# A change to a kernel

A Trainium2 kernel in Tile for eight cores. Each change is traced through the code before it is run; then its result is given, and at the end why.

## The inputs

From the reference program:

~~~python
D_MODEL = 1024
BATCH = 1
SEQ = 512
DEPTH = 1
CHUNK = 64
SUB_CHUNK = 16
HG_DK = 128
HG_HEADS = D_MODEL // HG_DK
HG_DV = D_MODEL // HG_HEADS
HG_FD = HG_HEADS * HG_DK
HG_DI = HG_HEADS * HG_DV
LB_TAIL_LOGIT = 2.0
GM_BLOCK = 128
GM_WIDTH = D_MODEL
GM_GROUPS = 8
GM_CG = GM_WIDTH // GM_GROUPS
D_FF = -(-8 * D_MODEL // (3 * 256)) * 256
IN_WIDTH = 2 * HG_FD + 2 * HG_DI + 2 * GM_WIDTH + 2 * D_MODEL
IN_SPLITS = (HG_FD, 2 * HG_FD, 2 * HG_FD + HG_DI, 2 * HG_FD + 2 * HG_DI,
             2 * HG_FD + 2 * HG_DI + GM_WIDTH, 2 * HG_FD + 2 * HG_DI + 2 * GM_WIDTH,
             2 * HG_FD + 2 * HG_DI + 2 * GM_WIDTH + D_MODEL)
DEEPNORM_ALPHA = (2.0 * DEPTH) ** 0.25
DEEPNORM_BETA = (8.0 * DEPTH) ** -0.25
LN_EPS = 1e-5
RMS_EPS = 1e-6
kernel_name = "hybrid_hgrn2_gmlp_deepnorm_adaln_block"
_first_inputs = setup_float32
_narrow_inputs = setup_float32
~~~

The reference program's inputs, by name, type and shape, before any split over the cores:

~~~text
x: bfloat16 [1, 512, 1024]
c: bfloat16 [1, 1024]
w_ada: bfloat16 [1, 1024, 6144]
b_ada: bfloat16 [1, 6144]
w_in: bfloat16 [1, 1024, 8192]
b_gate: bfloat16 [1, 2, 1024]
hgrn_lb_logits: bfloat16 [2, 1024]
hgrn_norm_w: bfloat16 [1, 128]
w_proj_a: bfloat16 [1, 1024, 1024]
gmlp_ln_w: bfloat16 [1, 1024]
gmlp_ln_b: bfloat16 [1, 1024]
gmlp_ws: bfloat16 [1, 8, 128, 128]
gmlp_bs: bfloat16 [1, 8, 128]
w_proj_b: bfloat16 [1, 1024, 1024]
w_out: bfloat16 [1, 1024, 1024]
ln1_w: bfloat16 [1, 1024]
ln1_b: bfloat16 [1, 1024]
w_ffn_in: bfloat16 [1, 1024, 5632]
w_ffn_out: bfloat16 [1, 2816, 1024]
ln2_w: bfloat16 [1, 1024]
ln2_b: bfloat16 [1, 1024]
~~~

## The kernel

This version passes the check below.

~~~python
from concourse import mybir
import concourse.bass as bass
from concourse.masks import make_identity
BF = mybir.dt.bfloat16
F32 = mybir.dt.float32
OP = mybir.AluOpType
AF = mybir.ActivationFunctionType
ET = mybir.EngineType
AXES = ("core_a", "core_b", "hbm")
GROUPS = [list(range(8))]
ALPHA = 2.0 ** 0.25
LN_EPS = 1e-5
RMS_EPS = 1e-6
LN_HALF = -0.6931471805599453
def input_shard_spec():
    return {
        "x": (None, AXES, None),
        "c": (None, AXES),
        "w_ada": (None, AXES, None),
        "w_ffn_out": (None, AXES, None),
        "w_proj_a": (None, None, AXES),
        "w_proj_b": (None, None, AXES),
        "gmlp_ws": (None, AXES, None, None),
        "gmlp_bs": (None, AXES, None),
        "b_gate": (None, None, AXES),
        "hgrn_lb_logits": (None, AXES),
        "gmlp_ln_w": (None, AXES),
        "gmlp_ln_b": (None, AXES),
    }
def kernel(tc, ins, outs):
    nc = tc.nc
    out = outs[0]
    V, S, G, T = nc.vector, nc.scalar, nc.gpsimd, nc.tensor
    D = nc.sync
    KORD = [0, 4, 1, 5, 2, 6, 3, 7]
    with tc.sbuf_pool(name="sb", bufs=1) as sb, tc.psum_pool(name="ps", bufs=1) as pp:
        TAGS = {"uT": "B", "hu": "B", "h1": "R1", "sf": "R1", "hn": "R2", "lf": "R2", "cu": "R3", "hA": "R3", "yA": "R1", "kv": "K4", "gt": "K4", "grow": "R4", "g2row": "R4"}
        def t(shape, dt, name):
            if name in TAGS:
                return sb.tile(shape, dt, name=name, tag=TAGS[name], bufs=1)
            return sb.tile(shape, dt, name=name)
        def bank(tag, bufs, dt=F32, n=512):
            return pp.tile([128, n], dt, name=tag, tag=tag, bufs=bufs)
        def zb():
            return bank("z", 3)
        def tb_(dt=F32):
            return bank("t", 2, dt, 512 if dt == F32 else 1024)
        def hb():
            return bank("h", 2)
        def sbk():
            return bank("s", 1)
        def after(dma, what, why):
            tc.add_manual_dep(dma.ins, what.ins.name,
                              mybir.DependencyInfo(mybir.DependencyClass.Sync, mybir.DependencyReason.DATA),
                              reason=why)
            return dma
        mp0a = t([128, 8, 16], F32, "mp0a")
        mva = t([128, 8, 16], F32, "mva")
        mp2a = t([128, 8, 24], F32, "mp2a")
        xg = t([128, 2, 8, 256], BF, "xg")
        ogall = t([128, 2, 8, 256], BF, "ogall")
        gmall = t([128, 2, 8, 256], BF, "gmall")
        tr = t([128, 8, 64], BF, "tr")
        hg = t([128, 2, 8, 256], BF, "hg")
        fr = t([128, 2, 8, 256], BF, "fr")
        fin = t([128, 2, 8, 256], BF, "fin")
        dests = [mp0a, mva, mp2a, xg, ogall, gmall, tr, hg, fr, fin]
        with tc.collective(replica_groups=GROUPS, shared_outs=[d[:] for d in dests], sems=17) as cc, \
                tc.manual_schedule(engines={ET.PE, ET.Activation, ET.DVE, ET.Pool, ET.SP}):
            sems = list(cc.sems)
            gates = t([128, 64], F32, "gates")
            ngate = [0]
            def gate():
                ngate[0] += 1
                return G.memset(gates[:, ngate[0]:ngate[0] + 1], 0.0)
            def send(dst, src, kind="gather"):
                r = sems.pop()
                kw = dict(repeat="R p f -> S p R f") if kind == "gather" else dict(rearrange="R p S f -> S p R f")
                inc = cc.remote_dma_broadcast_einops(dst, src, remote_sem=r, **kw)
                cc.wait_inc(r, inc, acquire=[dst])
            lnh = t([128, 1], F32, "lnh")
            V.memset(lnh[:], LN_HALF)
            dum = t([128, 4], F32, "dum")
            S.activation(dum[:, 0:1], lnh[:], AF.Sigmoid)
            xr = t([128, 512], BF, "xr")
            D.dma_start(out=xr[:], in_=ins["x"][0, :, :].rearrange("t (h d) -> h t d", h=2))
            cc_ = t([128, 1], BF, "cc_")
            D.dma_start(out=cc_[:], in_=ins["c"][0, :].rearrange("(p o) -> p o", o=1))
            wada = t([128, 6144], BF, "wada")
            D.dma_start(out=wada[:, 0:2048], in_=ins["w_ada"][0, :, 0:2048])
            pid = D.partition_id()
            win = ins["w_in"][0, :, :].rearrange("(k p) n -> p k n", p=128)
            w = {}
            def load_sec(name, s):
                w[name] = t([128, 8, 128], BF, "w_" + name)
                return D.dma_start(out=w[name][:], in_=win[:, :, bass.ds(pid * 128 + s * 1024, 128)])
            load_sec("f", 1)
            load_sec("q", 0)
            vec = t([56, 128], BF, "vec")
            D.dma_start(out=vec[0:48, :], in_=ins["b_ada"][0, :].rearrange("(k p) -> k p", p=128))
            D.dma_start(out=vec[48:50, :], in_=ins["b_gate"][0, :, :])
            D.dma_start(out=vec[50:52, :], in_=ins["hgrn_lb_logits"][:, :])
            D.dma_start(out=vec[52:53, :], in_=ins["hgrn_norm_w"][:, :])
            D.dma_start(out=vec[53:54, :], in_=ins["gmlp_ln_w"][:, :])
            idf = t([128, 128], F32, "idf")
            make_identity(nc, idf[:])
            mhalf = t([128, 4], F32, "mhalf")
            G.memset(mhalf[:], -0.5)
            fold = t([128, 2, 64], F32, "fold")
            for h in range(2):
                V.tensor_tensor(fold[:, h, :], idf[:, 0:64], idf[:, 64:128], OP.add)
            V.tensor_scalar(fold[:], fold[:], 1.0 / 1024.0, None, OP.mult)
            foldm = fold[:].rearrange("p a b -> p (a b)")
            def pe_warm(n, alloc=tb_):
                pw_ = alloc()
                for _ in range(n):
                    T.matmul(pw_[:], idb[:], warm[:], start=True, stop=True)
            def bn_parts(bsts, nm):
                mv = t([128, 2], F32, nm + "mv")
                V.bn_aggr(mv[:], bsts)
                V.scalar_tensor_tensor(mv[:, 1:2], mv[:, 0:1], mv[:, 0:1], mv[:, 1:2], OP.mult, OP.add)
                return mv[:]
            def fold_stats(parts, nm, fm=None):
                ps = tb_()
                fm = foldm if fm is None else fm
                for i, p in enumerate(parts):
                    T.matmul(ps[:, 0:2], fm, p, start=i == 0, stop=i == len(parts) - 1)
                var = t([128, 1], F32, nm + "var")
                V.tensor_scalar(var[:], ps[:, 0:1], ps[:, 0:1], ps[:, 1:2], OP.mult, OP.subtract)
                V.tensor_scalar(var[:], var[:], -1.0, LN_EPS, OP.mult, OP.add)
                rs = t([128, 1], F32, nm + "rs")
                G.tensor_tensor(rs[:], var[:], mhalf[:, 0:1], OP.pow)
                return ps[:, 0:1], rs[:]
            junk = t([128, 512], BF, "junk")
            junkd = t([128, 512], BF, "junkd")
            def transpose_send(xn, m, r, dst, nm):
                hx = t([128, 512], BF, nm + "x")
                xs = t([128, 512], BF, nm + "s")
                for j in range(2):
                    sl = slice(j * 256, (j + 1) * 256)
                    V.tensor_scalar(hx[:, sl], xn[:, sl], m, r, OP.subtract, OP.mult)
                pts = []
                for j in range(2):
                    pt = tb_(BF)
                    for b in range(2):
                        T.transpose(pt[:, b * 128:(b + 1) * 128], hx[:, (2 * j + b) * 128:(2 * j + b + 1) * 128], idb[:])
                    pts.append(pt)
                V.tensor_copy(xs[:, 0:256], pts[0][:, 0:256])
                send(dst[:, 0, :, :], xs[:, 0:256])
                S.copy(xs[:, 256:512], pts[1][:, 0:256])
                send(dst[:, 1, :, :], xs[:, 256:512])
            def modulate(g, sc, sh, u):
                for kp in range(8):
                    k = KORD[kp]
                    o = u[:, kp, :].rearrange("p (r t) -> p r t", r=8)
                    i = g[:, kp // 4, :, (kp % 4) * 64:(kp % 4) * 64 + 64]
                    if kp in (2, 6):
                        S.activation(o, i, AF.Identity, scale=sc[:, k:k + 1], bias=sh[:, k:k + 1])
                    else:
                        V.tensor_scalar(o, i, sc[:, k:k + 1], sh[:, k:k + 1], OP.mult, OP.add)
            mod = t([128, 48], F32, "mod")
            def mod_send(lo, hi, dst, nm, part=None, alloc=tb_):
                n = hi - lo
                pm = alloc()
                for j in range(lo, hi):
                    T.matmul(pm[:, j - lo:j - lo + 1], wada[:, j * 128:(j + 1) * 128], cond[:], start=True, stop=True)
                if dst is None:
                    V.tensor_copy(part, pm[:, 0:n])
                else:
                    part = t([128, n], F32, nm)
                    cp = (V.tensor_copy if lo == 0 else S.copy)(part[:], pm[:, 0:n])
                    send(dst[:], part[:])
                    return cp
            def mod_fin(lo, hi, src):
                V.tensor_reduce(mod[:, lo:hi], src.rearrange("p r n -> p n r"), mybir.AxisListType.X, OP.add)
                V.tensor_tensor(mod[:, lo:hi], mod[:, lo:hi], vecT[:, lo:hi], OP.add)
            csig = t([128, 1], F32, "csig")
            idb = t([128, 128], BF, "idb")
            V.tensor_copy(idb[:], idf[:])
            warm = t([128, 512], BF, "warm")
            V.memset(warm[:], 0.0)
            xst = t([128, 2], F32, "xst")
            V.tensor_scalar(junkd[:], xr[:], 1.0, 0.0, OP.mult, OP.add, accum_out=xst[:, 0:1])
            S.activation(junk[:], xr[:], AF.Square, accum_out=xst[:, 1:2])
            S.activation(csig[:], cc_[:], AF.Sigmoid)
            cond = t([128, 1], BF, "cond")
            V.tensor_tensor(cond[:], cc_[:], csig[:], OP.mult)
            m0, r0 = fold_stats([xst[:]], "x")
            mod_send(0, 16, mp0a, "mp0")
            pe_warm(1, hb)
            transpose_send(xr, m0, r0, xg, "x")
            gx = gate()
            pe_warm(4, hb)
            foldq = t([128, 4, 32], F32, "foldq")
            V.tensor_tensor(foldq[:], fold[:, 0, 0:32].unsqueeze(1).to_broadcast([128, 4, 32]),
                            fold[:, 0, 32:64].unsqueeze(1).to_broadcast([128, 4, 32]), OP.add)
            foldqm = t([128, 128], F32, "foldqm")
            V.tensor_scalar(foldqm[:], foldq[:].rearrange("p a b -> p (a b)"), 256.0, None, OP.mult)
            foldqs = foldq[:].rearrange("p a b -> p (a b)")
            ones1 = t([1, 128], BF, "ones1")
            V.memset(ones1[:], 1.0)
            rst = t([128, 256], F32, "rst")
            V.memset(rst[:], 0.0)
            V.memset(rst[:].rearrange("p (b i) -> p b i", i=16)[:, :, 0:1], 1.0)
            rsm = t([128, 256], F32, "rsm")
            V.tensor_scalar(rsm[:], rst[:], -1.0, 1.0, OP.mult, OP.add)
            PP = t([128, 8, 5, 4], F32, "PP")
            V.memset(PP[:], 1.0)
            V.tensor_reduce(mod[:, 0:16], mp0a[:].rearrange("p r n -> p n r"), mybir.AxisListType.X, OP.add)
            vecT = t([128, 54], F32, "vecT")
            pv = tb_(BF)
            T.transpose(pv[:, 0:54], vec[0:54, :], idb[0:54, 0:54])
            V.tensor_copy(vecT[:], pv[:, 0:54])
            V.tensor_scalar(vecT[:, 8:16], vecT[:, 8:16], 1.0, None, OP.add)
            V.tensor_tensor(mod[:, 0:16], mod[:, 0:16], vecT[:, 0:16], OP.add)
            pe_warm(2, hb)
            xq = t([128, 2, 256], BF, "xq")
            after(load_sec("u", 4), gx, "x first")
            wiv = t([128, 8, 256], BF, "wiv")
            D.dma_start(out=wiv[:, :, 0:128], in_=win[:, :, bass.ds(pid * 128 + 2 * 1024, 128)])
            D.dma_start(out=wiv[:, :, 128:256], in_=win[:, :, bass.ds(pid * 128 + 5 * 1024, 128)])
            load_sec("g", 3)
            for a in range(2):
                D.dma_start(out=xq[:, a, :], in_=ins["x"][0, a * 32:a * 32 + 32, :].rearrange("t (q d) -> q t d", q=4))
            ws = t([128, 128], BF, "ws")
            D.dma_start(out=ws[:], in_=ins["gmlp_ws"][0, 0, :, :])
            lnb_b = t([128, 128], BF, "lnb_b")
            D.dma_start(out=lnb_b[:], in_=ins["gmlp_ln_b"][0, :].partition_broadcast(128))
            bs_b = t([1, 128], BF, "bs_b")
            D.dma_start(out=bs_b[:], in_=ins["gmlp_bs"][0, :, :])
            D.dma_start(out=wada[:, 2048:3072], in_=ins["w_ada"][0, :, 2048:3072])
            load_sec("ga", 6)
            load_sec("gb", 7)
            wpa = t([128, 8, 128], BF, "wpa")
            D.dma_start(out=wpa[:], in_=ins["w_proj_a"][0, :, :].rearrange("(k p) n -> p k n", p=128))
            rows = {}
            def load_row(n):
                rows[n] = t([128, 256], BF, n)
                return D.dma_start(out=rows[n][:], in_=ins[n][0, :].rearrange("(q d) -> q d", q=4)
                            .unsqueeze(1).to_broadcast([4, 32, 256]))
            wpb = t([128, 8, 128], BF, "wpb")
            wpv = ins["w_proj_b"][0, :, :].rearrange("(k p) n -> p k n", p=128)
            D.dma_start(out=wpb[:, 0:4, :], in_=wpv[:, 0:4, :])
            mask = t([128, 64], BF, "mask")
            G.memset(mask[:], 1.0)
            G.affine_select(out=mask[:], in_=mask[:], pattern=[[1, 64]], compare_op=OP.is_ge, fill=0.0,
                            base=64, channel_multiplier=-1)
            G.affine_select(out=mask[0:64, :], in_=mask[0:64, :], pattern=[[1, 64]], compare_op=OP.is_ge, fill=0.0,
                            base=0, channel_multiplier=-1)
            kv = t([128, 4, 8, 64], BF, "kv")
            G.memset(kv[:], 0.0)
            sels = {}
            for lo, n in ((16, 24), (40, 48)):
                sels[lo] = t([48, 8, 128], BF, "sel%d" % lo)
                G.tensor_copy(sels[lo][0:n, :, :], idb[0:n, lo:lo + 8].unsqueeze(2).to_broadcast([n, 8, 128]))
            ax = t([128, 2, 256], F32, "ax")
            uT = t([128, 8, 512], BF, "uT")
            modulate(xg, mod[:, 8:16], mod[:, 0:8], uT)
            V.tensor_scalar(vecT[:, 32:40], vecT[:, 32:40], 1.0, None, OP.add)
            lbd = t([128, 1], F32, "lbd")
            V.tensor_tensor(lbd[:], vecT[:, 50:51], vecT[:, 51:52], OP.subtract)
            lb = t([128, 1], F32, "lb")
            S.activation(lb[:], lbd[:], AF.Sigmoid)
            omlb = t([128, 1], F32, "omlb")
            V.tensor_scalar(omlb[:], lb[:], -1.0, 1.0, OP.mult, OP.add)
            nomlb = t([128, 1], F32, "nomlb")
            V.tensor_scalar(nomlb[:], lb[:], 1.0, -1.0, OP.mult, OP.add)
            nwh = t([128, 1], F32, "nwh")
            V.tensor_scalar(nwh[:], vecT[:, 52:53], 0.5, None, OP.mult)
            bgh = t([128, 2], F32, "bgh")
            V.tensor_scalar(bgh[:], vecT[:, 48:50], 0.5, None, OP.mult)
            lnw = vecT[:, 53:54]
            def proj_mm(z, wt, kps):
                for kp in kps:
                    T.matmul(z[:], wt[:, KORD[kp], :], uT[:, kp, :], start=kp == 0, stop=kp == 7)
            def proj(wt):
                z = zb()
                proj_mm(z, wt, range(8))
                return z
            zf = zb()
            zq = zb()
            proj_mm(zf, w["f"], range(0, 4))
            proj_mm(zq, w["q"], range(0, 4))
            proj_mm(zf, w["f"], range(4, 8))
            proj_mm(zq, w["q"], range(4, 8))
            sf = t([128, 512], F32, "sf")
            S.activation(sf[:], zf[:], AF.Sigmoid)
            S.preload_act_table_set("natural_log_exp_and_others")
            HF = [slice(0, 256), slice(256, 512)]
            cu = t([128, 512], F32, "cu")
            lf = t([128, 512], F32, "lf")
            kk = t([128, 512], BF, "kk")
            iL = t([128, 512], BF, "iL")
            thq = t([128, 512], BF, "thq")
            Lt = cu[:].rearrange("p (c i s) -> p c i s", c=8, i=4)[:, :, :, 15]
            def decay(h):
                V.tensor_tensor_scan(cu[:, HF[h]], rst[:], sf[:, HF[h]], 1.0, OP.max, OP.mult)
            V.tensor_scalar(sf[:], sf[:], omlb[:], lb[:], OP.mult, OP.add)
            decay(0)
            V.tensor_scalar(kk[:], sf[:], -1.0, 1.0, OP.mult, OP.add)
            for h in range(2):
                S.activation(lf[:, HF[h]], sf[:, HF[h]], AF.Ln)
            for h in range(2):
                V.tensor_tensor_scan(lf[:, HF[h]], rsm[:], lf[:, HF[h]], 0.0, OP.mult, OP.add)
                S.activation(iL[:, HF[h]], lf[:, HF[h]], AF.Exp, scale=-1.0)
            q = t([128, 512], BF, "q")
            kU = t([128, 512], BF, "kU")
            ql = t([128, 512], BF, "ql")
            qC = t([128, 512], BF, "qC")
            kvd = kv[:].rearrange("p i c (j s) -> p i c j s", j=4)
            def v4(tile, h):
                return tile[:, HF[h]].rearrange("p (c j s) -> p c j s", c=4, j=4)
            def kside(h):
                cs = slice(4 * h, 4 * h + 4)
                for i in range(4):
                    V.tensor_tensor(PP[:, cs, i + 1, 0:i + 1], PP[:, cs, i, 0:i + 1],
                                    Lt[:, cs, i:i + 1].to_broadcast([128, 4, i + 1]), OP.mult)
                    V.tensor_tensor(kvd[:, i, cs, i, :], v4(kk, h)[:, :, i, :], v4(iL, h)[:, :, i, :], OP.mult)
                for j in range(3):
                    G.tensor_tensor(kvd[:, 3, cs, j, :], kvd[:, j, cs, j, :],
                                    PP[:, cs, 3, j:j + 1].to_broadcast([128, 4, 16]), OP.mult)
            def qside(h):
                cs = slice(4 * h, 4 * h + 4)
                for i in (2, 1):
                    for j in range(i):
                        V.tensor_tensor(kvd[:, i, cs, j, :], kvd[:, j, cs, j, :],
                                        PP[:, cs, i, j:j + 1].to_broadcast([128, 4, 16]), OP.mult)
            def qpart(h, which=(0, 1)):
                if which in (0, (0, 1)):
                    V.scalar_tensor_tensor(q[:, HF[h]], thq[:, HF[h]], 1.0, zq[:, HF[h]], OP.add, OP.mult)
                if which in (1, (0, 1)):
                    V.scalar_tensor_tensor(ql[:, HF[h]], q[:, HF[h]], 0.5, cu[:, HF[h]], OP.mult, OP.mult)
            def kUside(h):
                cs = slice(4 * h, 4 * h + 4)
                for j in range(4):
                    G.tensor_tensor(v4(kU, h)[:, :, j, :], kvd[:, j, cs, j, :],
                                    PP[:, cs, 4, j:j + 1].to_broadcast([128, 4, 16]), OP.mult)
            def qCside(h):
                V.tensor_tensor(v4(qC, h), v4(ql, h),
                                PP[:, 4 * h:4 * h + 4, 0:4, 0:1].to_broadcast([128, 4, 4, 16]), OP.mult)
            vtok = t([128, 4, 128], BF, "vtok")
            vg = t([128, 4, 128], BF, "vg")
            vst = t([128, 16], F32, "vst")
            ziv = []
            def iv(hh, aa=(0, 1)):
                if aa[0] == 0:
                    ziv.append((zb() if hh == 0 else hb())[:].rearrange("p (a n) -> p a n", a=2))
                for a in aa:
                    tt = hh * 2 + a
                    for kp in range(8):
                        T.matmul(ziv[hh][:, a, :], uT[:, kp, tt * 128:(tt + 1) * 128], wiv[:, KORD[kp], :],
                                 start=kp == 0, stop=kp == 7)
            psc = {}
            A = t([128, 4, 128], BF, "A")
            G.memset(A[:], 0.0)
            zer = t([128, 128], BF, "zer")
            G.memset(zer[:], 0.0)
            kUT = t([128, 4, 128], BF, "kUT")
            def scores(h, m=True):
                p = psc[h] = sbk()
                for c in range(4 * h, 4 * h + 4):
                    o = (c % 2) * 64
                    b = (c % 4) // 2
                    for i in range(4):
                        T.matmul(p[o:o + 64, b * 64 + 16 * i:b * 64 + 16 * i + 16], kv[:, i, c, :],
                                 ql[:, c * 64 + 16 * i:c * 64 + 16 * i + 16], start=True, stop=True)
                if m:
                    scores_mask(h)
            def scores_mask(h):
                p = psc[h]
                for o in (0, 64):
                    V.tensor_tensor(A[o:o + 64, 2 * h:2 * h + 2, o:o + 64],
                                    p[o:o + 64, 0:128].rearrange("p (b m) -> p b m", b=2),
                                    mask[o:o + 64, :].unsqueeze(1).to_broadcast([64, 2, 64]), OP.mult)
            pks = {}
            def kU_T(h, c=True):
                pk = pks[h] = tb_(BF)
                for b in range(2):
                    T.transpose(pk[:, b * 128:(b + 1) * 128], kU[:, (2 * h + b) * 128:(2 * h + b + 1) * 128], idb[:])
                if c:
                    kU_Tc(h)
            def kU_Tc(h):
                pk = pks[h]
                V.tensor_copy(kUT[:, 2 * h:2 * h + 2, :], pk[:, 0:256].rearrange("p (b n) -> p b n", b=2))
            Sb = [None] * 8
            Sf = [None] * 8
            Us = {}
            def states_mm(h):
                pe_, po_ = hb(), (zb() if h == 0 else tb_())
                last = 4 if h == 0 else 3
                U = [(pe_ if i % 2 == 0 else po_)[:, (i // 2) * 128:(i // 2) * 128 + 128] for i in range(last)]
                Us[h] = U
                for i in range(last):
                    n = 4 * h + i
                    o = (n % 2) * 64
                    T.matmul(U[i], kUT[o:o + 64, n // 2, :], vtok[o:o + 64, n // 2, :],
                             start=True, stop=True)
            def states_chain(h, idx):
                U = Us[h]
                for i in idx:
                    n = 4 * h + i
                    Sf[n] = t([128, 128], F32, "Sf%d" % n)
                    Sb[n] = t([128, 128], BF, "Sb%d" % n)
                    if n == 0:
                        V.tensor_copy(Sf[0][:], U[0])
                    else:
                        V.scalar_tensor_tensor(Sf[n][:], Sf[n - 1][:], PP[:, n, 4, 0:1], U[i],
                                               OP.mult, OP.add)
                    S.copy(Sb[n][:], Sf[n][:])
            pos = {}
            def outs_(h, mid=None):
                po = hb() if h == 0 else sbk()
                pos[h] = po
                for b in range(2):
                    reg = po[:, b * 128:b * 128 + 128]
                    T.matmul(reg, A[:, 2 * h + b, :], vtok[:, 2 * h + b, :], start=True, stop=False)
                    if mid and b == 1:
                        mid()
                    for c in range(4 * h + 2 * b, 4 * h + 2 * b + 2):
                        o = (c % 2) * 64
                        T.matmul(reg[o:o + 64, :], qC[:, c * 64:(c + 1) * 64], Sb[c - 1][:] if c else zer[:],
                                 start=False, stop=True)
            oss = t([128, 4], F32, "oss")
            orr = t([128, 4], F32, "orr")
            on = t([128, 512], BF, "on")
            og = t([128, 512], BF, "og")
            gate_t = t([128, 512], BF, "gate_t")
            def rms_sq(h):
                for b in range(2):
                    S.activation(junk[:, 0:128], pos[h][:, b * 128:(b + 1) * 128], AF.Square,
                                 accum_out=oss[:, 2 * h + b:2 * h + b + 1])
            def rms_pow(h):
                s2 = slice(2 * h, 2 * h + 2)
                V.tensor_scalar(oss[:, s2], oss[:, s2], 1.0 / 128.0, RMS_EPS, OP.mult, OP.add)
                G.tensor_tensor(orr[:, s2], oss[:, s2], mhalf[:, 0:2], OP.pow)
            def rms_on(h):
                for b in range(2):
                    n = 2 * h + b
                    V.tensor_scalar(on[:, n * 128:(n + 1) * 128], pos[h][:, b * 128:(b + 1) * 128],
                                    orr[:, n:n + 1], None, OP.mult)
            def og_send(h, mid=None):
                pot = tb_(BF)
                for b in range(2):
                    if mid and b == 1:
                        mid()
                    T.transpose(pot[:, b * 128:(b + 1) * 128], on[:, (2 * h + b) * 128:(2 * h + b + 1) * 128], idb[:])
                V.scalar_tensor_tensor(og[:, HF[h]], pot[:, 0:256], nwh[:], gate_t[:, HF[h]], OP.mult, OP.mult)
                send(ogall[:, h, :, :], og[:, HF[h]])
            zu = proj(w["u"])
            S.activation(dum[:, 2:3], lnh[:], AF.Gelu)
            kside(0)
            qside(0)
            kUside(0)
            decay(1)
            G.memset(ws[0:64, 64:128], 0.0)
            def gelu_v(hh, mid=None):
                S.copy(vtok[:, hh * 2:hh * 2 + 2, :], ziv[hh][:, :, 0:128])
                if mid:
                    mid()
                for tt in (2 * hh, 2 * hh + 1):
                    S.activation(vg[:, tt, :], ziv[hh][:, tt % 2, 128:256], AF.Gelu, accum_out=vst[:, tt:tt + 1])
                    last = S.activation(junk[:, 0:128], vg[:, tt, :], AF.Square, accum_out=vst[:, 4 + tt:5 + tt])
                return last
            def row_parts(lo, n, f, alloc=tb_):
                pmt = alloc()
                T.transpose(pmt[0:n, 0:128], mod[:, 0:n], idf[:])
                modT = t([48, 128], BF, "modT%d" % lo)
                V.tensor_scalar(modT[0:n, :], pmt[0:n, 0:128], f, None, OP.mult)
                return modT
            def row_half(row, modT, lo, n, h, alloc=tb_, copy=True):
                pg = alloc()
                for b in range(4):
                    T.matmul(pg[:, b * 128:(b + 1) * 128], sels[lo][0:n, h * 4 + b, :], modT[0:n, :],
                             start=True, stop=True)
                if copy:
                    S.copy(row[:, h * 512:(h + 1) * 512], pg[:])
                return pg
            iv(0)
            iv(1, (0,))
            kside(1)
            kUside(1)
            qside(1)
            kU_T(0)
            iv(1, (1,))
            ug = t([128, 512], BF, "ug")
            def thq_():
                for h in range(2):
                    S.activation(thq[:, HF[h]], zq[:, HF[h]], AF.Tanh, scale=0.5)
            gelu_v(0, thq_)
            S.activation(ug[:], zu[:], AF.Gelu)
            qpart(0, 0)
            qpart(1, 0)
            qpart(0, 1)
            states_mm(0)
            scores(0, False)
            mod_send(16, 24, None, "mp1", vst[:, 8:16])
            gvl = gelu_v(1)
            send(mva[:], vst[:])
            states_chain(0, (0,))
            scores_mask(0)
            kU_T(1, False)
            zg = zb()
            proj_mm(zg, w["g"], range(0, 4))
            qpart(1, 1)
            scores(1, False)
            zga = zb()
            proj_mm(zga, w["ga"], range(0, 1))
            states_chain(0, (1,))
            kU_Tc(1)
            states_mm(1)
            qCside(0)
            states_chain(0, (2,))
            qCside(1)
            states_chain(0, (3,))
            pw = tb_(BF)
            T.transpose(pw[:, 0:128], ws[:], idb[:])
            wsT = t([128, 128], BF, "wsT")
            S.copy(wsT[:], pw[:, 0:128])
            proj_mm(zga, w["ga"], range(1, 2))
            outs_(0)
            scores_mask(1)
            G.tensor_scalar(ax[:], xq[:], ALPHA, None, OP.mult)
            proj_mm(zg, w["g"], range(4, 8))
            states_chain(1, (0,))
            rms_sq(0)
            vt = t([128, 8], F32, "vt")
            V.tensor_reduce(vt[:], mva[:, :, 0:8].rearrange("p r n -> p n r"), mybir.AxisListType.X, OP.add)
            states_chain(1, (1,))
            V.tensor_scalar(vt[:], vt[:], 1.0 / 1024.0, None, OP.mult)
            states_chain(1, (2,))
            V.tensor_scalar(oss[:, 0:2], oss[:, 0:2], 1.0 / 128.0, RMS_EPS, OP.mult, OP.add)
            G.tensor_tensor(orr[:, 0:2], oss[:, 0:2], mhalf[:, 0:2], OP.pow)
            vm2 = t([128, 4], F32, "vm2")
            V.tensor_tensor(vm2[:], vt[:, 0:4], vt[:, 0:4], OP.mult)
            V.tensor_reduce(mod[:, 16:24], mva[:, :, 8:16].rearrange("p r n -> p n r"), mybir.AxisListType.X, OP.add)
            V.tensor_tensor(vm2[:], vt[:, 4:8], vm2[:], OP.subtract)
            V.tensor_tensor(mod[:, 16:24], mod[:, 16:24], vecT[:, 16:24], OP.add)
            vrs = t([128, 4], F32, "vrs")
            V.tensor_scalar(vm2[:], vm2[:], LN_EPS, None, OP.add)
            G.tensor_tensor(vrs[:], vm2[:], mhalf[:], OP.pow)
            thg = t([128, 512], BF, "thg")
            S.activation(thg[:], zg[:], AF.Tanh, scale=0.5)
            outs_(1, lambda: proj_mm(zga, w["ga"], range(2, 3)))
            V.scalar_tensor_tensor(gate_t[:], thg[:], 1.0, zg[:], OP.add, OP.mult)
            def rms_on_s(h):
                for b in range(2):
                    n = 2 * h + b
                    S.mul(on[:, n * 128:(n + 1) * 128], pos[h][:, b * 128:(b + 1) * 128], orr[:, n:n + 1])
            rms_on_s(0)
            rms_sq(1)
            pb = tb_()
            T.matmul(pb[:, 0:128], lnb_b[:], wsT[:], start=True, stop=False)
            T.matmul(pb[:, 0:128], ones1[:], bs_b[:], start=False, stop=True)
            hB = t([128, 128], F32, "hB")
            proj_mm(zga, w["ga"], range(3, 5))
            S.copy(hB[:], pb[:, 0:128])
            og_send(0)
            rms_pow(1)
            proj_mm(zga, w["ga"], range(5, 8))
            zgb = zb()
            vn = t([128, 4, 128], BF, "vn")
            psv = hb()
            for tt in range(4):
                V.tensor_scalar(vn[:, tt, :], vg[:, tt, :], vt[:, tt:tt + 1], vrs[:, tt:tt + 1], OP.subtract, OP.mult)
            rms_on_s(1)
            def sv(tt):
                T.matmul(psv[:, tt * 128:(tt + 1) * 128], vn[:, tt, :], wsT[:], start=True, stop=True)
            t1 = t([128, 4, 128], BF, "t1")
            gm = t([128, 512], BF, "gm")
            def t1_(h):
                V.scalar_tensor_tensor(t1[:, 2 * h:2 * h + 2, :],
                                       psv[:, HF[h]].rearrange("p (a n) -> p a n", a=2), lnw,
                                       hB[:].unsqueeze(1).to_broadcast([128, 2, 128]), OP.mult, OP.add)
            def gm_(h):
                r = V.tensor_tensor(gm[:, HF[h]], t1[:, 2 * h:2 * h + 2, :].rearrange("p a n -> p (a n)"),
                                    ug[:, HF[h]], OP.mult)
                send(gmall[:, h, :, :], gm[:, HF[h]])
                return r
            proj_mm(zgb, w["gb"], range(0, 1))
            sv(0)
            sv(1)
            pmt = tb_()
            T.transpose(pmt[0:24, 0:128], mod[:, 0:24], idf[:])
            t1_(0)
            gm_(0)
            modT16 = t([48, 128], BF, "modT16")
            V.tensor_scalar(modT16[0:24, :], pmt[0:24, 0:128], 0.5, None, OP.mult)
            proj_mm(zgb, w["gb"], range(1, 3))
            og_send(1)
            sv(2)
            sv(3)
            t1_(1)
            gmi = gm_(1)
            proj_mm(zgb, w["gb"], range(3, 4))
            g1row = t([128, 1024], BF, "grow")
            row_half(g1row, modT16, 16, 24, 0)
            proj_mm(zgb, w["gb"], range(4, 5))
            row_half(g1row, modT16, 16, 24, 1)
            ga = t([128, 512], BF, "ga")
            S.activation(ga[:], zga[:], AF.Tanh, scale=0.5, bias=bgh[:, 0:1])
            proj_mm(zgb, w["gb"], range(5, 8))
            gb = t([128, 512], BF, "gb")
            S.activation(gb[:], zgb[:], AF.Tanh, scale=0.5, bias=bgh[:, 1:2])
            S.activation(dum[:, 1:2], mhalf[:, 0:1], AF.Sqrt, scale=-1.0)
            epsb = t([128, 1], F32, "epsb")
            G.memset(epsb[:], LN_EPS)
            wout = t([128, 8, 1024], BF, "wout")
            wov = ins["w_out"][0, :, :].rearrange("(k p) n -> p k n", p=128)
            after(D.dma_start(out=wpb[:, 4:8, :], in_=wpv[:, 4:8, :]), gvl, "exchange first")
            for k in range(8):
                d = D.dma_start(out=wout[:, k, :], in_=wov[:, k, :])
                if k == 5:
                    after(d, gmi, "exchange first")
            def scale_wout(k, e=V):
                e.tensor_tensor(wout[:, k, :], wout[:, k, :], g1row[:], OP.mult)
            ta = t([128, 512], BF, "ta")
            tb = t([128, 512], BF, "tb")
            tm = t([128, 8, 64], BF, "tm")
            tmf = tm[:].rearrange("p a b -> p (a b)")
            for k in range(4):
                scale_wout(k)
            scale_wout(4, G)
            pyas = [zb(), zb()]
            pybs = [hb(), hb()]
            for h in range(2):
                for py, wt, src, gt_, to in ((pyas[h], wpa, ogall, ga, ta), (pybs[h], wpb, gmall, gb, tb)):
                    for k in range(8):
                        T.matmul(py[:, 0:256], wt[:, k, :], src[:, h, k, :], start=k == 0, stop=k == 7)
                    V.scalar_tensor_tensor(to[:, HF[h]], gt_[:, HF[h]], 1.0, py[:, 0:256], OP.add, OP.mult)
                tmi = V.tensor_tensor(tmf[:, HF[h]], ta[:, HF[h]], tb[:, HF[h]], OP.add)
            send(tr[:], tm[:], "a2a")
            for k in (5, 6, 7):
                scale_wout(k)
            wfi = ins["w_ffn_in"][0, :, :].rearrange("(k p) n -> p k n", p=128)
            wab = t([128, 8, 704], BF, "wab")
            load_row("ln1_w")
            load_row("ln1_b")
            wfo = t([128, 3, 1024], BF, "wfo")
            after(D.dma_start(out=wada[:, 3072:6144], in_=ins["w_ada"][0, :, 3072:6144]), tmi, "mix first")
            D.dma_start(out=wab[:, :, 0:352], in_=wfi[:, :, bass.ds(pid * 352, 352)])
            QS = [slice(q * 32, q * 32 + 32) for q in range(4)]
            QC = [slice(q * 256, q * 256 + 256) for q in range(4)]
            def fold_mm(part, fm):
                ps = tb_()
                T.matmul(ps[:, 0:2], fm, part, start=True, stop=True)
                return ps
            def fold_var(ps, nm, root=True):
                var = t([128, 1], F32, nm + "var")
                V.tensor_scalar(var[:], ps[:, 0:1], ps[:, 0:1], ps[:, 1:2], OP.mult, OP.subtract)
                if root:
                    sd = t([128, 1], F32, nm + "sd")
                    S.activation(sd[:], var[:], AF.Sqrt, scale=-1.0, bias=epsb[:])
                    return sd
                V.tensor_scalar(var[:], var[:], -1.0, LN_EPS, OP.mult, OP.add)
                rs = t([128, 1], F32, nm + "rs")
                G.tensor_tensor(rs[:], var[:], mhalf[:, 0:1], OP.pow)
                return rs[:]
            def rcp(sd):
                V.reciprocal(sd[:], sd[:])
                return sd[:]
            pmx = [zb(), hb()]
            for a in range(2):
                T.matmul(pmx[a][:, 0:256], idf[:], ax[:, a, :], start=True, stop=False)
            pe_warm(2, sbk)
            for a in range(2):
                for k in range(8):
                    for q in range(4):
                        T.matmul(pmx[a][QS[q], 0:256], tr[:, k, a * 32:a * 32 + 32], wout[:, k, QC[q]],
                                 start=False, stop=k == 7)
            hbn = t([128, 2, 6], F32, "hbn")
            hA = t([128, 2, 256], F32, "hA")
            hn = t([128, 2, 256], F32, "hn")
            hst = t([128, 2, 2], F32, "hst")
            mv = [t([128, 2], F32, "mv%d" % a) for a in range(2)]
            f1 = [None, None]
            r1 = [None, None]
            def bn_a(a, src):
                V.bn_stats(hbn[:, a, :], src)
            def bn_b(a):
                V.bn_aggr(mv[a][:], hbn[:, a:a + 1, :])
            def bn_c(a):
                V.scalar_tensor_tensor(mv[a][:, 1:2], mv[a][:, 0:1], mv[a][:, 0:1], mv[a][:, 1:2], OP.mult, OP.add)
            def ln1_a(a):
                V.scalar_tensor_tensor(hA[:, a, :], pmx[a][:, 0:256], f1[a][:, 0:1], rows["ln1_w"][:],
                                       OP.subtract, OP.mult)
            def ln1_b(a):
                V.scalar_tensor_tensor(hn[:, a, :], hA[:, a, :], r1[a], rows["ln1_b"][:], OP.mult, OP.add,
                                       accum_out=hst[:, a, 0:1])
                S.activation(junk[:, 0:256], hn[:, a, :], AF.Square, accum_out=hst[:, a, 1:2])
            bn_a(0, pmx[0][:, 0:256])
            bn_b(0)
            bn_c(0)
            f1[0] = fold_mm(mv[0][:], foldqm[:])
            pe_warm(3, sbk)
            bn_a(1, pmx[1][:, 0:256])
            r1[0] = fold_var(f1[0], "h1a")
            bn_b(1)
            ln1_a(0)
            bn_c(1)
            mp2i = mod_send(24, 48, mp2a, "mp2", alloc=sbk)
            f1[1] = fold_mm(mv[1][:], foldqm[:])
            after(D.dma_start(out=wab[:, :, 352:704], in_=wfi[:, :, bass.ds(pid * 352 + 2816, 352)]), mp2i, "exchange first")
            r1[0] = rcp(r1[0])
            ln1_b(0)
            r1[1] = fold_var(f1[1], "h1b")
            ln1_a(1)
            r1[1] = rcp(r1[1])
            f2 = [fold_mm(hst[:, 0, :], foldqs), None]
            r2 = [fold_var(f2[0], "h2a"), None]
            pe_warm(5, sbk)
            ln1_b(1)
            hx = t([128, 2, 256], BF, "hx")
            hs = t([128, 2, 256], BF, "hs")
            def u2_x(a):
                V.tensor_scalar(hx[:, a, :], hn[:, a, :], f2[a][:, 0:1], rcp(r2[a]), OP.subtract, OP.mult)
                pt = tb_(BF)
                for b in range(2):
                    T.transpose(pt[:, b * 128:(b + 1) * 128], hx[:, a, b * 128:(b + 1) * 128], idb[:])
                return pt
            def scale_wfo(m, e=V):
                n = 128 if m < 2 else 96
                e.tensor_tensor(wfo[0:n, m, :], wfo[0:n, m, :], g2row[0:n, :], OP.mult)
            pt = u2_x(0)
            f2[1] = fold_mm(hst[:, 1, :], foldqs)
            mod_fin(24, 48, mp2a[:])
            hsi = S.copy(hs[:, 0, :], pt[:, 0:256])
            send(hg[:, 0, :, :], hs[:, 0, :])
            after(D.dma_start(out=wfo[:, 0, :], in_=ins["w_ffn_out"][0, 32:160, :]), hsi, "exchange first")
            r2[1] = fold_var(f2[1], "h2b")
            pe_warm(3, sbk)
            pt = u2_x(1)
            hsi = V.tensor_copy(hs[:, 1, :], pt[:, 0:256])
            send(hg[:, 1, :, :], hs[:, 1, :])
            after(D.dma_start(out=wfo[:, 1, :], in_=ins["w_ffn_out"][0, 160:288, :]), hsi, "exchange first")
            D.dma_start(out=wfo[0:64, 2, :], in_=ins["w_ffn_out"][0, 288:352, :])
            D.dma_start(out=wfo[64:96, 2, :], in_=ins["w_ffn_out"][0, 0:32, :])
            load_row("ln2_w")
            load_row("ln2_b")
            modT40 = row_parts(40, 48, 1.0, zb)
            pe_warm(2, sbk)
            g2row = t([128, 1024], BF, "g2row")
            pg2 = row_half(g2row, modT40, 40, 48, 0, zb, False)
            ha = t([128, 2, 256], F32, "ha")
            G.tensor_scalar(ha[:], hn[:], ALPHA, None, OP.mult)
            hu = t([128, 2, 8, 256], BF, "hu")
            gt = t([128, 2, 3, 256], BF, "gt")
            fp = t([128, 2, 8, 256], BF, "fp")
            def modulate2(a, ks=range(8)):
                for k in ks:
                    o = hu[:, a, k, :].rearrange("p (r t) -> p r t", r=8)
                    i = hg[:, a, :, (k % 2) * 128 + (k // 2) * 32:(k % 2) * 128 + (k // 2) * 32 + 32]
                    if k in (2, 4, 7):
                        S.activation(o, i, AF.Identity, scale=mod[:, 32 + k:33 + k], bias=mod[:, 24 + k:25 + k])
                    else:
                        V.tensor_scalar(o, i, mod[:, 32 + k:33 + k], mod[:, 24 + k:25 + k], OP.mult, OP.add)
            def in_mm(pz, i, a, m, k):
                c = i * 352 + 32 + m * 128
                T.matmul(pz[:, 0:256], wab[:, k, c:c + 128], hu[:, a, k, :], start=k == 0, stop=k == 7)
            def in_act(a, m, acc):
                sl = sb.tile([128, 256], BF, name="sl", bufs=2)
                S.activation(sl[:], acc[0][:, 0:256], AF.Silu)
                V.tensor_tensor(gt[:, a, m, :], acc[1][:, 0:256], sl[:], OP.mult)
            def ffn_in(a, m):
                acc = (zb(), hb())
                for i in range(2):
                    for k in range(8):
                        in_mm(acc[i], i, a, m, k)
                in_act(a, m, acc)
            def ffn_in2(a):
                px, py = zb(), sbk()
                for k in range(8):
                    for lo, hi, c in ((0, 32, 288), (32, 64, 320), (64, 96, 352), (96, 128, 0)):
                        T.matmul(px[lo:hi, 0:256], wab[:, k, c:c + hi - lo], hu[:, a, k, :], start=k == 0, stop=k == 7)
                for k in range(8):
                    for lo in (0, 1):
                        T.matmul(py[lo * 64:lo * 64 + 64, 0:128], wab[:, k, 640:704],
                                 hu[:, a, k, lo * 128:lo * 128 + 128], start=k == 0, stop=k == 7)
                sl = sb.tile([128, 256], BF, name="sl", bufs=2)
                sm = t([128, 256], BF, "sm%d" % a)
                S.activation(sm[64:96, :], px[96:128, 0:256], AF.Silu)
                S.activation(sl[0:64, 0:128], px[0:64, 0:128], AF.Silu)
                S.activation(sl[64:128, 0:128], px[0:64, 128:256], AF.Silu)
                V.tensor_tensor(gt[64:96, a, 2, :], px[64:96, 0:256], sm[64:96, :], OP.mult)
                for lo in (0, 1):
                    V.tensor_tensor(gt[0:64, a, 2, lo * 128:lo * 128 + 128], py[lo * 64:lo * 64 + 64, 0:128],
                                    sl[lo * 64:lo * 64 + 64, 0:128], OP.mult)
            def ffo(pf, a, s, ms):
                for m in ms:
                    n = 128 if m < 2 else 96
                    for q in range(4):
                        T.matmul(pf[QS[q], (s % 2) * 256:(s % 2) * 256 + 256],
                                 gt[0:n, a, m, s * 32:s * 32 + 32], wfo[0:n, m, QC[q]], start=m == 0, stop=m == 2)
            def ffn_out(a):
                banks = [zb(), hb(), zb(), hb()]
                for ms in ((0, 1), (2,)):
                    for i in range(4):
                        ffo(banks[i], a, 2 * i, ms)
                for i in range(4):
                    ffo(banks[i], a, 2 * i + 1, (0, 1, 2))
                    eng = V.tensor_copy if i % 2 == 0 else S.copy
                    last = eng(fp[:, a, 2 * i:2 * i + 2, :], banks[i][:].rearrange("p (a n) -> p a n", a=2))
                send(fr[:, a, :, :], fp[:, a, :, :], "a2a")
                return last
            yA = t([128, 2, 256], F32, "yA")
            yo = t([128, 2, 256], BF, "yo")
            psF = [None, None]
            fs = t([128, 256], F32, "fs")
            def fin_sum_v(j):
                c = slice(j * 128, j * 128 + 128)
                V.tensor_reduce(fs[:, c], fr[:, 0, :, c].rearrange("p r n -> p n r"), mybir.AxisListType.X, OP.add)
            def fin_stats_v():
                V.tensor_tensor(fs[:], fs[:], ha[:, 0, :], OP.add)
                psF[0] = fs
                bn_a(0, fs[:])
                bn_b(0)
                bn_c(0)
            def fin_sum(a, alloc, n):
                psF[a] = alloc()
                T.matmul(psF[a][:, 0:256], idf[:], ha[:, a, :], start=True, stop=False)
                pe_warm(n, hb)
                for r in range(8):
                    T.matmul(psF[a][:, 0:256], idb[:], fr[:, a, r, :], start=False, stop=r == 7)
                bn_a(a, psF[a][:, 0:256])
                bn_b(a)
                bn_c(a)
            def fin_norm(a):
                f3 = fold_mm(mv[a][:], foldqm[:])
                r3 = fold_var(f3, "y%d" % a, a == 1)
                V.scalar_tensor_tensor(yA[:, a, :], psF[a][:, 0:256], f3[:, 0:1], rows["ln2_w"][:], OP.subtract, OP.mult)
                V.scalar_tensor_tensor(yo[:, a, :], yA[:, a, :], rcp(r3) if a else r3, rows["ln2_b"][:], OP.mult, OP.add)
                for ps in ((slice(0, 128),) if a == 0 else (slice(0, 64), slice(64, 128))):
                    send(fin[ps, a, :, :], yo[ps, a, :])
            def store(a, gate_on=None):
                for q in range(4):
                    d = D.dma_start(out=out[0, :, QC[q]].rearrange("(r a t) d -> a t r d", r=8, a=2)[a],
                                    in_=fin[QS[q], a, :, :])
                    if gate_on is not None and q == 0:
                        after(d, gate_on, "exchange first")
            modulate2(0)
            S.copy(g2row[:, 0:512], pg2[:])
            S.activation(dum[:, 3:4], lnh[:], AF.Silu)
            acc0 = (zb(), hb())
            acc1 = (zb(), hb())
            for k in range(8):
                for m, acc in enumerate((acc0, acc1)):
                    for i in range(2):
                        in_mm(acc[i], i, 0, m, k)
                if k == 2:
                    row_half(g2row, modT40, 40, 48, 1)
                    scale_wfo(2, G)
                    scale_wfo(0)
                    scale_wfo(1)
            in_act(0, 0, acc0)
            in_act(0, 1, acc1)
            modulate2(1, (0, 1, 3))
            ffn_in2(0)
            modulate2(1, (2, 4, 5, 6, 7))
            ffn_out(0)
            ffn_in(1, 0)
            fin_sum_v(0)
            ffn_in(1, 1)
            fin_sum_v(1)
            ffn_in2(1)
            fin_stats_v()
            last = ffn_out(1)
            S.activation(dum[:, 0:1], mhalf[:, 0:1], AF.Sqrt, scale=-1.0)
            fin_norm(0)
            store(0, last)
            fin_sum(1, zb, 4)
            fin_norm(1)
            store(1)
~~~

## The check

Each version is built for the chip and then run in the instruction-level simulator with its race detector on. The run must end, and the outputs must be finite and agree with the reference within bounds. A version can fail by a data race, a semaphore race, a deadlock, NaN or inf, wrong values, a read of memory that it has not written, or a refusal by the build. The simulator fills memory that was never written with NaN and refuses most reads of bytes that still belong to an earlier tile. Tile gives a tile its slot at its first write; tiles of one tag take their slots in the order in which the code first writes them, while other ready work may be reordered; a deadlock over slots is found when the kernel is built.

## Change 1, to the kernel above

~~~diff
--- before.py
+++ after.py
@@ -65,7 +65,7 @@
         fr = t([128, 2, 8, 256], BF, "fr")
         fin = t([128, 2, 8, 256], BF, "fin")
         dests = [mp0a, mva, mp2a, xg, ogall, gmall, tr, hg, fr, fin]
-        with tc.collective(replica_groups=GROUPS, shared_outs=[d[:] for d in dests], sems=17) as cc, \
+        with tc.collective(replica_groups=GROUPS, shared_outs=[d[:] for d in dests], sems=19) as cc, \
                 tc.manual_schedule(engines={ET.PE, ET.Activation, ET.DVE, ET.Pool, ET.SP}):
             sems = list(cc.sems)
             gates = t([128, 64], F32, "gates")
@@ -788,17 +788,22 @@
                 for m in ms:
                     n = 128 if m < 2 else 96
                     for q in range(4):
-                        T.matmul(pf[QS[q], (s % 2) * 256:(s % 2) * 256 + 256],
+                        o = 0 if s == 7 else (s % 2) * 256
+                        T.matmul(pf[QS[q], o:o + 256],
                                  gt[0:n, a, m, s * 32:s * 32 + 32], wfo[0:n, m, QC[q]], start=m == 0, stop=m == 2)
             def ffn_out(a):
                 banks = [zb(), hb(), zb(), hb()]
                 for ms in ((0, 1), (2,)):
                     for i in range(4):
                         ffo(banks[i], a, 2 * i, ms)
-                for i in range(4):
+                for i in range(3):
                     ffo(banks[i], a, 2 * i + 1, (0, 1, 2))
                     eng = V.tensor_copy if i % 2 == 0 else S.copy
-                    last = eng(fp[:, a, 2 * i:2 * i + 2, :], banks[i][:].rearrange("p (a n) -> p a n", a=2))
+                    eng(fp[:, a, 2 * i:2 * i + 2, :], banks[i][:].rearrange("p (a n) -> p a n", a=2))
+                b7 = sbk()
+                ffo(b7, a, 7, (0, 1, 2))
+                S.copy(fp[:, a, 6, :], banks[3][:, 0:256])
+                last = S.copy(fp[:, a, 7, :], b7[:, 0:256])
                 send(fr[:, a, :, :], fp[:, a, :, :], "a2a")
                 return last
             yA = t([128, 2, 256], F32, "yA")
@@ -828,7 +833,7 @@
                 r3 = fold_var(f3, "y%d" % a, a == 1)
                 V.scalar_tensor_tensor(yA[:, a, :], psF[a][:, 0:256], f3[:, 0:1], rows["ln2_w"][:], OP.subtract, OP.mult)
                 V.scalar_tensor_tensor(yo[:, a, :], yA[:, a, :], rcp(r3) if a else r3, rows["ln2_b"][:], OP.mult, OP.add)
-                for ps in ((slice(0, 128),) if a == 0 else (slice(0, 64), slice(64, 128))):
+                for ps in ((slice(0, 128),) if a == 0 else QS):
                     send(fin[ps, a, :, :], yo[ps, a, :])
             def store(a, gate_on=None):
                 for q in range(4):
~~~

### Trace

1. Hunks in order.
   - `sems=17` becomes `sems=19`: the size of the list that `send` pops.
   - `ffo`: the column offset becomes `o = 0 if s == 7 else (s % 2) * 256`.
   - `ffn_out`: the odd loop drops to `range(3)`. Group s=7 moves to `b7 = sbk()` (tag "s", bufs 1), and two ScalarE copies fill `fp[:, a, 6, :]` and `fp[:, a, 7, :]`.
   - `fin_norm`: for a=1 the two 64-partition sends become four over `QS`.

2. Does 19 match the pops? Calls of `send`, in order: mp0a 1, xg 2 (total 3), mva 1 (4), ogall 2 (6), gmall 2 (8), tr 1 (9), mp2a 1 (10), hg 2 (12), fr 2 (14), fin a=0 1 (15), fin a=1 now 4 (19). `mod_send(16, 24, None, ...)` takes the `dst is None` branch and pops nothing. With the old 2 at the end the total was 17, which matches the old constant. So 19 pops meet 19 entries: none is left over, and `sems.pop()` never meets an empty list. Each send still has a semaphore of its own, so no increment of one transfer can satisfy the wait of another.

3. `ffo` offsets by hand. s=0: o=0; s=1: 256; s=2: 0; s=5: 256; s=6: 0; s=7: 0. The slice `o:o + 256` is always 256 wide, and the moving operand `wfo[0:n, m, QC[q]]` is 256 wide. The stationary slice `gt[0:n, a, m, s * 32:s * 32 + 32]` gives 32 output partitions, which fits `QS[q]`. For s=7 it is columns 224:256 of 256, in bounds. The name `o` is local to `ffo` and shadows nothing read later there.

4. Does s=7 at offset 0 overwrite s=6? That would happen if it went to banks[3]. The call is `ffo(b7, a, 7, (0, 1, 2))`, and b7 is a tile of tag "s", while banks[3] comes from `hb()`. The loop `range(3)` issues only s=1, 3, 5 to banks 0, 1, 2. Nothing puts s=7 into banks[3].

5. Accumulation bits. The Trainium skill's PSUM page states that a `first_mm` matmul clears the bits of the whole 2 KiB bank in the quadrants that it writes.
   - In banks 0 to 2 the even group gets m=0, 1 in the first pass and m=2 in the second. Only afterwards does the odd group start with m=0. The even sums are complete by then; clearing bits keeps the data.
   - Banks[3] now has only the even group, finished at m=2.
   - In b7 the four q write four different quadrants, each starting at m=0. Order inside is m=0 for q=0..3, then m=1, then m=2, so each start touches only its own quadrant.
   No open group loses its bits.

6. Are all bytes that the copies read written? For i=0, 1, 2 the copy takes the whole bank, with both halves written by s=2i and s=2i+1. `banks[3][:, 0:256]` was written by s=6 on all four quadrants; its columns 256:512 are no longer written, and no line reads them now. `b7[:, 0:256]` is written by s=7 on all four quadrants. Destinations: slots 0,1; 2,3; 4,5 from the loop, then 6 and 7. So `send(fr[:, a, :, :], fp[:, a, :, :], "a2a")` finds all eight slots filled. The copies go from fp32 PSUM to bf16 SBUF on ScalarE, which may read PSUM; [128,256] matches on both sides.

7. PSUM space: z 3, t 2, h 2, s 1, total 8 banks of 2 KiB. The tag "s" existed already, so no bank is added.

8. Can the single "s" slot deadlock? Writers of that tag near the change, in order: py in `ffn_in2(0)`, b7 for a=0, py in `ffn_in2(1)`, b7 for a=1.
   - b7(0) needs py(0) read out. Its readers are the VectorE lines `V.tensor_tensor(gt[0:64, a, 2, ...], py[...], ...)`, issued before `ffn_out(0)`; their other operand `sl` comes from ScalarE activations of px, whose matmuls come earlier on TensorE. The same gt bytes feed m=2 of every bank, so TensorE already needs those instructions.
   - py(1) needs `S.copy(fp[:, a, 7, :], b7...)` of a=0. ScalarE has before it the copies of banks[1] and banks[3], which depend only on earlier matmuls.
   - b7(1) needs the py(1) reads on VectorE. Ahead of those stand `fin_sum_v(0)` and `fin_sum_v(1)`, which wait for fr of half 0 from all cores. That send follows the b7(0) copy and nothing of half 1, so every core can reach it.
   The chain runs forward only. After b7(1), `fin_sum(1, zb, 4)` warms with `hb` and nobody asks for "s" again.

9. Release of the h and z banks. Does the reordered tail hold one too long? banks[3] is now read by a ScalarE copy issued after the b7 matmuls but dependent only on s=6. The next `hb()` users, `ffn_in(1, 0)` or the warm-up, wait for that copy. ScalarE reaches it after its copy of banks[1]. No later work is needed for the release.

10. Engines on one bank: ScalarE reads banks[3] while TensorE writes b7. These are different banks; two live tiles never share one. Within b7 the copy depends on the last matmul by its tile access.

11. `last` is still a ScalarE copy, now of slot 7, and `store(0, last)` uses `dma.ins` with `what.ins.name`, so it needs an instruction object. `S.copy` supplied one on the last trip before as well. It lies before `fin_norm(0)` and `store(0, last)`, so the edge points backward in program order.

12. Four sends of `fin` for a=1. `QS` is a list of slices 0:32, 32:64, 64:96, 96:128, assigned before any call of `fin_norm`; iterating it yields slices like the old tuples. `fin[ps, 1, :, :]` is 32 x 8 x 256 and `yo[ps, 1, :]` is 32 x 256, as the "R p f -> S p R f" pattern asks. The quarters are disjoint and cover 128 partitions. `store(1)` reads `fin[QS[q], 1, :, :]`, each exactly one quarter, and each has its own `cc.wait_inc(r, inc, acquire=[dst])`. The internals of that einops call are not printed; the shape change is only the partition count. On every core the quarters go in the same order, so even a wait placed between two sends is met by peers.

13. Weighing: counts, shapes, coverage and slot order all close. The riskiest new access is b7 in the one-slot tag "s", closed by the py reads in `ffn_in2` that precede `ffn_out` and by `last = S.copy(fp[:, a, 7, :], b7[:, 0:256])`, which frees it. What remains open is only an unseen limit on 32-partition sends or on 19 semaphores. The forecast is that the version passes.

Verdict before the run: it passes the check (chance of passing: 91 in 100).

### Result

The version passed the check.

## Why change 1 passed

A near version read memory that it had not written, or went out of bounds:

~~~text
concourse.bass_interp.WorkerFailure: Worker process crashed during simulation: 1 (exit code 1), 2 (exit code 1), 3 (exit code 1), 4 (exit code 1), 6 (exit code 1), 8 (exit code 1)
Worker 1 raised RuntimeError: Attempt to read data for psum tensor h_1089 (id: 64) accessed memory that's potentially conflicting with
- h_621 (line 43, id: 31)
- h_972 (line 43, id: 57)
~~~

From that version to this one:

~~~diff
--- before.py
+++ after.py
@@ -790,5 +790,5 @@
                     for q in range(4):
                         o = 0 if s == 7 else (s % 2) * 256
-                    T.matmul(pf[QS[q], o:o + 256],
+                        T.matmul(pf[QS[q], o:o + 256],
                                  gt[0:n, a, m, s * 32:s * 32 + 32], wfo[0:n, m, QC[q]], start=m == 0, stop=m == 2)
             def ffn_out(a):
~~~

The easiest place to break was the matmul in `ffo`. Each bank is copied out over all 128 partitions, so all four 32-partition quadrants must be written, and each matmul writes one, `pf[QS[q], o:o + 256]`. The matmul stands inside `for q in range(4):`, after the new line for `o`. So q = 0 to 3 run for each m, in all four banks and in `b7`, before `eng(...)` or `S.copy` reads them.

In the near version the matmul is indented one level less, so it runs once per m, with the last q, 3. Only partitions 96 to 127 are written; 0 to 95 are left out. `S.copy` of `banks[1]` or `banks[3]`, both from `hb()`, then reads bytes that earlier tiles of tag "h" last wrote. The message says this: a read of `h_1089` conflicts with `h_621` and `h_972`. Which of the two banks `h_1089` is, the message does not say; `banks[1]` is likely, being copied first.

The rule is the check's own: most reads of bytes that still belong to an earlier tile are refused, and this `S.copy` is one of them. What a chip would return was not run.

The trace in hindsight. The forecast was right. Steps 5 and 6 decided it: step 6 found both halves of banks 0 to 2 written, and all four quadrants of `banks[3]` and `b7`; step 5 read the matmul as run for every q, and neither named the indentation as the risk.

Step 8 is false at "nothing of half 1": `modulate2(1, (0, 1, 3))` and `modulate2(1, (2, 4, 5, 6, 7))` stand before `ffn_out(0)` on VectorE and ScalarE and read `hg[:, 1]`. Its conclusion stands, since `send(hg[:, 1, :, :], hs[:, 1, :])` is issued earlier.

Two slips change no conclusion. Step 2 lists its sends as in order, but `og_send(0)`, `gm_(0)`, `og_send(1)` and `gm_(1)` alternate; the total of 19 is right. Step 9 has the next `hb()` user wait for the copy of `banks[3]`; tag "h" has two slots and `banks[1]` is copied earlier, so `ffn_in(1, 0)` need not wait for it.

Step 12 rested on unprinted einops internals; the pass settles, for the simulator, 32-partition sends and 19 semaphores.

To carry over. When a line is inserted into the loop over `q` that fills a PSUM tile quadrant by quadrant, check that the matmul still runs for every q, because the later copy reads all 128 partitions.
